# A change to a kernel

A Trainium2 kernel in raw Bass. Each change is traced through the code before it is run; then its result is given, and at the end why.

## The inputs

From the reference program:

~~~python
D_MODEL = 1024
BATCH = 1
SEQ = 512
DEPTH = 1
PLE_DIM = 256
D_MIX = D_MODEL
CONV_CH = D_MIX // 2
CONV_GROUPS = 8
CONV_WIDTH = 31
ATTN_WIDTH = D_MIX - CONV_CH
HEAD_DIM = 64
N_HEADS = ATTN_WIDTH // HEAD_DIM
ROT_DIM = HEAD_DIM // 4
ROPE_THETA = 500000.0
MOBA_BLOCK = 256
MOBA_TOPK = 3
Q_CHUNK = 16
N_GROUPS = 4
EXPERTS_PER_GROUP = 8
N_EXPERTS = N_GROUPS * EXPERTS_PER_GROUP
TOPK_IN_GROUP = 2
D_EXPERT = D_MODEL // 4
IN_COLS = 2 * CONV_CH + 3 * ATTN_WIDTH
EPS = 1e-6
kernel_name = 'hymba_conformer_moba_hmoe_block'
_drawn_inputs = setup_inputs
def setup_inputs(seed: int = 0) -> dict:
    key = jax.random.key(seed)
    ks = jax.random.split(key, 24)
    f32 = jnp.float32
    nrm = lambda k, shape, s: jax.random.normal(k, shape, f32) * s
    L = DEPTH
    return {
        'x': nrm(ks[0], (BATCH, SEQ, D_MODEL), 1.0),
        'p': nrm(ks[1], (DEPTH, BATCH, SEQ, PLE_DIM), 1.0),
        'g_mix': 1.0 + nrm(ks[2], (L, D_MODEL), 0.02),
        'w_in': nrm(ks[3], (L, D_MODEL, IN_COLS), D_MODEL ** -0.5),
        'w_dw': nrm(ks[4], (L, CONV_WIDTH, CONV_CH), CONV_WIDTH ** -0.5),
        'b_dw': nrm(ks[5], (L, CONV_CH), 0.02),
        'conv_ln_g': 1.0 + nrm(ks[6], (L, CONV_CH), 0.02),
        'conv_ln_b': nrm(ks[7], (L, CONV_CH), 0.02),
        'beta_conv': 1.0 + nrm(ks[8], (L, CONV_CH), 0.02),
        'beta_attn': 1.0 + nrm(ks[9], (L, ATTN_WIDTH), 0.02),
        'w_out': nrm(ks[10], (L, D_MIX, D_MODEL), D_MIX ** -0.5),
        'g_ffn': 1.0 + nrm(ks[11], (L, D_MODEL), 0.02),
        'w_group': nrm(ks[12], (L, D_MODEL, N_GROUPS), D_MODEL ** -0.5),
        'b_group': nrm(ks[13], (L, N_GROUPS), 0.01),
        'w_erouter': nrm(ks[14], (L, N_GROUPS, D_MODEL, EXPERTS_PER_GROUP), D_MODEL ** -0.5),
        'b_erouter': nrm(ks[15], (L, N_GROUPS, EXPERTS_PER_GROUP), 0.01),
        'w_gate': nrm(ks[16], (L, N_EXPERTS, D_MODEL, D_EXPERT), D_MODEL ** -0.5),
        'w_up': nrm(ks[17], (L, N_EXPERTS, D_MODEL, D_EXPERT), D_MODEL ** -0.5),
        'w_down': nrm(ks[18], (L, N_EXPERTS, D_EXPERT, D_MODEL), D_EXPERT ** -0.5),
        'g_ple': 1.0 + nrm(ks[19], (L, D_MODEL), 0.02),
        'w_ple_gate': nrm(ks[20], (L, D_MODEL, D_MODEL), D_MODEL ** -0.5),
        'b_ple_gate': nrm(ks[21], (L, D_MODEL), 0.02),
        'w_ple_proj': nrm(ks[22], (L, PLE_DIM, D_MODEL), PLE_DIM ** -0.5),
        'g_final': 1.0 + nrm(ks[23], (D_MODEL,), 0.02),
    }
def setup_inputs(seed=0):
    import zlib
    import numpy as np
    out = dict(_drawn_inputs(seed))
    spreads = {}
    factors = {'conv_ln_g': 10.525,
     'conv_ln_b': 11.102,
     'beta_conv': 11.3,
     'beta_attn': 10.546,
     'b_group': 31.334,
     'b_erouter': 34.079,
     'g_ple': 64.0,
     'b_ple_gate': 64.0,
     'g_final': 8.495,
     'g_ffn': 4.983}
    for name, (base, spread) in spreads.items():
        noise = np.random.default_rng([zlib.crc32(name.encode()), seed]).standard_normal(out[name].shape)
        drawn = base * np.exp(spread * noise) if base else spread * noise
        out[name] = __import__('jax').numpy.asarray(drawn.astype(out[name].dtype))
    for name, factor in factors.items():
        out[name] = (out[name] * factor).astype(out[name].dtype)
    return out
~~~

## The kernel

This version passes the check below. Parts that the changes do not touch are left out, as marked.

~~~python
from contextlib import ExitStack
import concourse.bass as bass
import concourse.mybir as mybir
import numpy as np
F32 = mybir.dt.float32
I32 = mybir.dt.int32
ALU = mybir.AluOpType
ACT = mybir.ActivationFunctionType
AX = mybir.AxisListType
P = 128
D = 1024
S = 512
TT = S // P
DK = D // P
# ... lines 15 to 18 left out
TAPS = 31
EPS = 1e-6
NG, NE, EG = 4, 32, 8
NR = NG + NE
F = 256
FK = F // P
CAP = 64
# ... lines 26 to 31 stand in the diff
C_MASK = 4 * P
# ... lines 33 to 43 stand in the diff
Q_BETA = CM * PM
Q_MIX, Q_FFN, Q_PLE = Q_BETA + CM, Q_BETA + CM + DK, Q_BETA + CM + 2 * DK
Q_RB = Q_BETA + CM + 3 * DK
Q_END = Q_RB + 1
def constants():
    c = np.zeros((P, C_END), np.float32)
    i = np.arange(P)
    c[:, C_ID:C_ID + P] = np.eye(P)
# ... lines 52 to 58 left out
    c[:, C_IOTA:C_IOTA + P] = i[None, :]
    c[:, C_MASK + S - P:C_MASK + S] = np.where(i[None, :] <= i[:, None], 0.0, -FAR)
    inv = np.power(np.float32(THETA), -np.arange(0, ROT, 2, dtype=np.float32) / np.float32(ROT))
    ang = np.arange(S, dtype=np.float32)[:, None] * inv[None, :]
    d = i % DH
    turned = d < ROT
    c[:, C_COS:C_COS + S] = np.where(turned[:, None], np.cos(ang).T[d % (ROT // 2)], 1.0)
# ... lines 66 to 75 stand in the diff
class Banks:
    def __init__(self, full, free):
        self.full, self.free = full, free
        self.place, self.count = {}, [0] * len(full)
    def use(self, name, bank):
        self.count[bank] += 1
        self.place[name] = (bank, self.count[bank])
    def bank(self, name):
# ... lines 84 to 94 left out
def plan_banks(banks):
    for k in range(DK):
# ... lines 97 to 135 left out
    for q in range(2 * TT):
        banks.use(("pgate", q), 4 + q % 4)
def build(nc, x, w_in, w_out, w_r, w_gate, w_up, w_down, w_pg, w_pp, pT, b_pg, g_final, prm, cst, out):
    ctx = ExitStack()
    with ctx:
        def sb(name, shape, dt=F32):
            return ctx.enter_context(nc.sbuf_tensor(name, shape, dt))
# ... lines 143 to 149 stand in the diff
        arena = sb("arena", [P, 14592])
        c = sb("c", [P, C_END])
        ones = sb("ones", [P, P])
        pr = sb("pr", [P, Q_END])
        wr = sb("wr", [P, DK, NR])
        lnr = sb("lnr", [P, S])
        mean_w = sb("mean_w", [P, P])
        sq = sb("sq", [P, 4, TT])
        ss = sb("ss", [P, 4, TT])
        rs = sb("rs", [P, 4, TT])
        gsq = sb("gsq", [P, TT])
        gss = sb("gss", [P, 2, TT])
        grs = sb("grs", [P, 2, TT])
        nmax = sb("nmax", [P, 2, 2])
        psum_p = sb("psum_p", [P, 2, 2])
        pinv = sb("pinv", [P, 2, 2])
# ... lines 166 to 180 stand in the diff
        logT = lnr[0:NR, :]
        mixc = mix[:, 0:CM * S].rearrange("p (m t) -> p m t", m=CM)
        mixa = mix[:, CM * S:2 * CM * S].rearrange("p (m t) -> p m t", m=CM)
        plep = mix[:, :].rearrange("p (t n) -> p t n", t=TT)
        hT = ar(0, DK * S).rearrange("p (k t) -> p k t", k=DK)
        prob = ar(0, 2048).rearrange("p (b h k) -> p b h k", b=2, h=2)
        probT = ar(2048, 2048).rearrange("p (b h k) -> p b h k", b=2, h=2)
        xg = ar(0, 2 * D).rearrange("p (b n) -> p b n", b=2)
        xgT = ar(2048, 2 * D).rearrange("p (b k t) -> p b k t", b=2, k=DK)
        qz = ar(4096, NH * S).rearrange("p (h t) -> p h t", h=NH)
        xn = ar(4096, TT * D).rearrange("p (t k n) -> p t k n", t=TT, k=DK)
        xn_rows = ar(4096, TT * D).rearrange("p (t n) -> p t n", t=TT)
        yb = ar(4096, 2 * D).rearrange("p (b n) -> p b n", b=2)
# ... lines 194 to 196 left out
        kT = ar(8192, CM * S).rearrange("p (m t) -> p m t", m=CM)
        wpp = ar(8192, PK * D).rearrange("p (k n) -> p k n", k=PK)
        vr = ar(10240, TT * CH).rearrange("p (t n) -> p t n", t=TT)
        pTs = ar(10240, PK * S).rearrange("p (k t) -> p k t", k=PK)
        onehot = ar(11264, 2 * TT * P).rearrange("p (j n) -> p j n", j=2 * TT)
        U = S + TAPS - 1
        u = ar(12288, CM * U).rearrange("p (m t) -> p m t", m=CM)
        sqa = ar(12288, CM * S).rearrange("p (m t) -> p m t", m=CM)
# ... lines 205 to 208 left out
        junk0 = mix[:, 0:D]
        junk = ar(12288, D)
        flat = [wring[:, s].rearrange("p a n -> p (a n)") for s in range(2)]
        win = [flat[i // 3][:, (i % 3) * 4096:(i % 3 + 1) * 4096].rearrange("p (k n) -> p k n", k=DK)
# ... lines 213 to 215 left out
        wpg = flat[0][:, 0:DK * D].rearrange("p (k n) -> p k n", k=DK)
        yg = flat[1][:, 0:8 * D].rearrange("p (j n) -> p j n", j=8)
        gfin = flat[1][:, 8 * D:9 * D]
        brow = flat[1][0:1, 9 * D:10 * D]
        sgate = flat[1][:, 10 * D:12 * D].rearrange("p (b n) -> p b n", b=4)
        up_w = [[wring[:, s, a, 0:4096].rearrange("p (w k n) -> p w k n", w=2, k=DK) for a in range(2)]
# ... lines 222 to 224 left out
        pb = [ctx.enter_context(nc.psum_tensor(f"bank{i}", [P, 512], F32)) for i in range(8)]
        banks = Banks([sem(f"bank_full{i}") for i in range(8)], [sem(f"bank_free{i}") for i in range(8)])
        plan_banks(banks)
        def bk(name):
            return pb[banks.bank(name)]
        def filled(ins, name):
            ins.then_inc(banks.full[banks.bank(name)], 1)
        def emptied(ins, name):
            ins.then_inc(banks.free[banks.bank(name)], 1)
# ... lines 234 to 239 left out
        pg_loaded = sem("pg_loaded")
# ... lines 241 to 262 left out
        rstep = sem("rstep")
        exp_in = sem("exp_in")
        exp_out = sem("exp_out")
        chosen = sem("chosen")
        list_in = sem("list_in")
        list_ready = sem("list_ready")
        list_full = sem("list_full")
        rounds_ready = sem("rounds_ready")
        up_loaded = [[sem(f"up_loaded{s}{a}") for a in range(2)] for s in range(2)]
# ... lines 272 to 277 stand in the diff
        up_done = sem("up_done")
        sil_ready = sem("sil_ready")
        hid_ready = sem("hid_ready")
        hidT_full = sem("hidT_full")
        hidT_ready = sem("hidT_ready")
        down_done = [sem(f"down_done{s}") for s in range(2)]
        ya_ready, yd_ready = sem("ya_ready"), sem("yd_ready")
        y_stored = [sem(f"y_stored{s}") for s in range(2)]
        yg_loaded = [sem(f"yg_loaded{t}") for t in range(TT)]
# ... lines 287 to 290 left out
        def wait(eng, s, v):
            if not isinstance(v, int) or v > 0:
                eng.wait_ge(s, v)
        def expert_rounds(eng, one_round, between):
            one_round(0, True)
            eng.wait_ge(rounds_ready, 1)
            n = eng.value_load(rounds[0:1, 0:1], min_val=1, max_val=S // CAP)
            with eng.If(n > 1):
                with eng.Fori(1, n) as r:
                    between(r)
                    one_round(r, False)
            return n
        def expert_pairs(eng, r, first, pair):
            if first:
                for s in range(2):
                    pair(s, s, s, 0, False)
            with eng.Fori(1 if first else 0, PAIRS // 2 - 1) as i:
                for s in range(2):
                    pair(r * PAIRS + 2 * i + s, 2 * i + s, s, r * (PAIRS // 2) + i, False)
            for s in range(2):
                pair(r * PAIRS + PAIRS - 2 + s, PAIRS - 2 + s, s, r * (PAIRS // 2) + PAIRS // 2 - 1, s == 1)
        block = ctx.enter_context(nc.Block())
        @block.sync
        def _(sp):
            for t in range(TT):
                sp.dma_start(xs[:, t, :], x[t * P:(t + 1) * P, :]).then_inc(x_loaded[t], 16)
            w_in_k = w_in.rearrange("(p k) n -> p k n", k=DK)
            for i in range(5):
                sp.dma_start(win[i], w_in_k[:, :, i * 512:(i + 1) * 512]).then_inc(win_loaded[i], 16)
            sp.dma_start(woc, w_out[0:CH, :].rearrange("(m p) n -> p m n", p=P)).then_inc(woc_loaded, 16)
            def load_up(s, e):
                for a in range(2):
                    for w, src in enumerate((w_gate, w_up)):
                        sp.dma_start(up_w[s][a][:, w],
                                     src[bass.ds(e + a, 1)].rearrange("e (p k) n -> p (e k) n", k=DK)
                                     ).then_inc(up_loaded[s][a], 16)
            def load_down(s, e):
                for a in range(2):
                    sp.dma_start(dn_w[s][a],
                                 w_down[bass.ds(e + a, 1)].rearrange("e (p k) n -> p (e k) n", k=FK)
                                 ).then_inc(dn_loaded[s][a], 16)
            banks.wait_full(sp, ("raw", 3))
            load_up(0, 0)
            load_down(0, 0)
            banks.wait_full(sp, ("raw", 7))
            sp.dma_start(woa, w_out[CH:2 * CH, :].rearrange("(m p) n -> p m n", p=P)).then_inc(woa_loaded, 16)
            banks.wait_full(sp, ("attn", CM - 1))
            sp.dma_start(wpp, w_pp.rearrange("(p k) n -> p k n", k=PK)).then_inc(ple_loaded, 16)
            sp.dma_start(pTs, pT.rearrange("(p k) n -> p k n", k=PK)).then_inc(ple_loaded, 16)
# ... lines 340 to 352 stand in the diff
                    for s in range(2):
                        sp.wait_ge(up_done, r * PAIRS + s - 1)
                        load_up(s, 2 * s)
                        sp.wait_ge(down_done[s], r * half)
                        load_down(s, 2 * s)
                with sp.Fori(1, half) as i:
                    for s in range(2):
                        n = r * PAIRS + 2 * i + s
                        sp.wait_ge(up_done, n - 1)
# ... lines 362 to 371 stand in the diff
                sp.wait_ge(o_ready, t + 1)
                sp.dma_start(out[t * P:(t + 1) * P, :], xn_rows[:, t, :]).then_inc(out_stored, 16)
            sp.wait_ge(out_stored, 16 * TT)
        @block.gpsimd
        def _(pool):
            qz_h = qz.rearrange("p (m h) t -> p m h t", h=2)
            banks.wait_full(pool, ("x", DK - 1))
# ... lines 379 to 383 left out
            for j in range(2 * CM):
# ... lines 385 to 388 left out
                pool.tensor_tensor(qraw[:, b, :], qraw[:, b, :], c[:, C_COS:C_COS + S], ALU.mult).then_inc(qcos_done, 1)
                pool.wait_ge(qcos_done, j + 1)
                banks.wait_emptied(pool, ("rot", j))
                if j < CM:
                    for hh in range(2):
# ... lines 394 to 396 left out
                        pool.tensor_tensor(qz[rows, 2 * j + hh, :], qraw[rows, b, :], qsin[rows, b, :],
                                           ALU.add).then_inc(rope_done, 1)
                else:
                    pool.tensor_tensor(kT[:, j - CM, :], qraw[:, b, :], qsin[:, b, :], ALU.add).then_inc(rope_done, 1)
            pool.wait_ge(rope_done, 3 * CM)
            for m in range(CM):
                pool.wait_ge(osq_ready, m + 1)
                pool.tensor_scalar(mixc[:, m, :], mixc[:, m, :], pr[:, m * PM + TAPS + 3:m * PM + TAPS + 4],
                                   None, ALU.mult).then_inc(mixc_ready, 1)
            for t in range(TT):
# ... lines 407 to 443 stand in the diff
            act.dma_start(c[:, C_MASK:C_END], cst[:, C_MASK:C_END]).then_inc(const_loaded, 16)
            act.dma_start(pr[:], prm).then_inc(prm_loaded, 16)
            act.dma_start(wr[:], w_r.rearrange("(p k) n -> p k n", k=DK)).then_inc(prm_loaded, 16)
            eps = c[:, C_EPS:C_EPS + 1]
            def mean_root(which, t, unused):
                act.activation(unused, xs[:, t, :], ACT.Square, accum_out=sq[:, which, t:t + 1]).then_inc(root_ready, 1)
                act.wait_ge(root_ready, 2 * (which * TT + t) + 1)
                act.activation(ss[:, which, t:t + 1], sq[:, which, t:t + 1], ACT.Sqrt, scale=1.0 / D, bias=eps).then_inc(root_ready, 1)
# ... lines 452 to 456 left out
            for k in range(1, DK, 2):
# ... lines 458 to 535 left out
            act.activation(rt[:, 0, :, 0:NG], rt[:, 0, :, 0:NG], ACT.Exp).then_inc(exp_out, 1)
            act.wait_ge(exp_in, 2)
            act.activation(sm[:, 6, :], sm[:, 6, :], ACT.Exp).then_inc(exp_out, 1)
            for q in range(2 * TT):
                ple_out(q)
            def pair(n, g, s, h, last):
                act.wait_ge(up_done, n + 1)
                wait(act, hid_ready, n - 1)
                act.activation(sil[:, s, :], pb[2 + s][:, 0:F], ACT.Silu).then_inc(sil_ready, 1)
                act.wait_ge(hidT_full, n + 1)
# ... lines 546 to 552 stand in the diff
                act.wait_ge(x2_ready, 2 * (t + 1))
                mean_root(2, t, junk)
            for q in range(2 * TT):
                banks.wait_full(act, ("pgate", q))
                if q >= 4:
                    act.wait_ge(x3_ready, 2 * (q - 3))
                emptied(act.activation(sgate[:, q % 4, :], bk(("pgate", q))[:], ACT.Sigmoid), ("pgate", q))
# ... lines 560 to 563 left out
        def _(dve):
# ... lines 565 to 572 left out
            def permuted(ap):
                return ap.rearrange("p (n k) -> p k n", k=DK)
# ... lines 575 to 577 left out
            def normal_rows(which, t):
                inverse(which, t)
                dve.tensor_scalar(xn[:, t], permuted(xs[:, t, :]), rs[:, which, t:t + 1], None, ALU.mult).then_inc(xn_ready, 1)
# ... lines 581 to 583 left out
            for k in range(0, DK, 2):
                banks.wait_full(dve, ("x", k))
                emptied(dve.tensor_scalar(hT[:, k, :], bk(("x", k))[:], pr[:, Q_MIX + k:Q_MIX + k + 1], None, ALU.mult), ("x", k))
            taps = [0]
            def glu(m):
# ... lines 589 to 592 left out
                emptied(dve.tensor_tensor(u[:, m, TAPS - 1:U], bk(("val", m))[:], sg[:, m, :], ALU.mult), ("val", m))
            def tap(m, j):
                for mm in (m, m + 1):
                    w = pr[:, mm * PM + j:mm * PM + j + 1]
                    if j == 0:
                        ins = dve.tensor_scalar(mixc[:, mm, :], u[:, mm, 0:S], w, pr[:, mm * PM + TAPS:mm * PM + TAPS + 1],
                                                ALU.mult, ALU.add)
                    else:
                        dve.wait_ge(tap_done, taps[0] - 1)
                        ins = dve.scalar_tensor_tensor(out=mixc[:, mm, :], in0=u[:, mm, j:j + S], scalar=w,
                                                       in1=mixc[:, mm, :], op0=ALU.mult, op1=ALU.add)
                    ins.then_inc(tap_done, 1)
                    taps[0] += 1
            def turn(j):
# ... lines 607 to 609 left out
                emptied(dve.tensor_tensor(qsin[:, j % 2, :], bk(("rot", j))[:], c[:, C_SIN:C_SIN + S], ALU.mult), ("rot", j))
# ... lines 611 to 636 left out
            for m in range(CM):
                dve.tensor_tensor(mixc[:, m, :], mixc[:, m, :], lnr[:], ALU.mult).then_inc(z_ready, 1)
# ... lines 639 to 649 left out
            def normalise(u_):
# ... lines 651 to 655 left out
                for hh in range(2):
                    dve.tensor_scalar(prob[:, b, hh, 0:n], prob[:, b, hh, 0:n], pinv[:, b, hh:hh + 1], None,
                                      ALU.mult).then_inc(prob_ready, 1)
            def attn_out(m):
                dve.wait_ge(sqa_ready, m + 1)
                emptied(dve.tensor_scalar(mixa[:, m, :], bk(("attn", m))[:], pr[:, Q_BETA + m:Q_BETA + m + 1], None,
                                          ALU.mult), ("attn", m))
# ... lines 663 to 677 left out
            def add_scaled(name, w, t, half):
                cols = xs[:, t, half * 512:(half + 1) * 512]
                emptied(dve.scalar_tensor_tensor(out=cols, in0=bk(name)[:], scalar=grs[:, w, t:t + 1], in1=cols,
                                                 op0=ALU.mult, op1=ALU.add), name)
                banks.wait_emptied(dve, name)
            def columns_out(kind, t, gains):
                for kh in range(2):
                    name = (kind, t, kh)
                    banks.wait_full(dve, name)
                    emptied(dve.tensor_tensor(
                        hT[:, 4 * kh:4 * kh + 4, t * P:(t + 1) * P], bk(name)[:].rearrange("p (k n) -> p k n", k=4),
                        pr[:, gains + 4 * kh:gains + 4 * kh + 4].rearrange("p (k n) -> p k n", n=1).broadcast_to([P, 4, P]),
                        ALU.mult), name)
            for q in range(2 * TT):
                t, half = q // 2, q % 2
                banks.wait_full(dve, ("outc", q))
                add_scaled(("outc", q), 0, t, half)
                banks.wait_full(dve, ("outa", q))
                add_scaled(("outa", q), 1, t, half)
                if half == 0 and t >= 1:
                    normal_rows(1, t - 1)
                if half == 1 and t >= 2:
# ... lines 700 to 704 left out
            def step(ins):
                n[0] += 1
                ins.then_inc(rstep, 1)
                dve.wait_ge(rstep, n[0])
            def wide(ap, k):
                return ap.rearrange("p (t n) -> p t n", n=1).broadcast_to([P, TT, k])
            def table(col, k):
                return c[:, col:col + k].rearrange("p (a n) -> p a n", a=1).broadcast_to([P, TT, k])
            def first_hot(out_ap, in_ap, top, scratch, weights, k):
                step(dve.tensor_tensor(scratch, in_ap, wide(top, k), ALU.is_equal))
                step(dve.tensor_tensor(scratch, scratch, table(weights, k), ALU.mult))
                step(dve.tensor_reduce(sm[:, 0, :], scratch, AX.X, ALU.max))
                step(dve.tensor_tensor(out_ap, scratch, wide(sm[:, 0, :], k), ALU.is_equal))
# ... lines 718 to 721 left out
            step(dve.tensor_reduce(sm[:, 1, :], grp, AX.X, ALU.max))
            dve.tensor_tensor(rt[:, 0, :, 0:NG], grp, wide(sm[:, 1, :], NG), ALU.subtract).then_inc(exp_in, 1)
            first_hot(rt[:, 1, :, 0:NG], grp, sm[:, 1, :], rt[:, 2, :, 0:NG], C_GRP, NG)
            step(dve.tensor_scalar(rt[:, 2, :, 0:NG], rt[:, 1, :, 0:NG], -1.0, FAR, ALU.add, ALU.mult))
            for t in range(TT):
                ins = dve.tensor_tensor(
                    rt[:, 3, t, :].rearrange("p (g e) -> p g e", g=NG), lg[:, t, NG:NR].rearrange("p (g e) -> p g e", g=NG),
                    rt[:, 2, t, 0:NG].rearrange("p (g e) -> p g e", e=1).broadcast_to([P, NG, EG]), ALU.add)
            step(ins)
            step(dve.tensor_reduce(sm[:, 2, :], rt[:, 3], AX.X, ALU.max))
            first_hot(hot[:, 0], rt[:, 3], sm[:, 2, :], rt[:, 4], C_RANK, NE)
            step(dve.tensor_scalar(rt[:, 4], hot[:, 0], -FAR, None, ALU.mult))
            step(dve.tensor_tensor(rt[:, 5], rt[:, 3], rt[:, 4], ALU.add))
            step(dve.tensor_reduce(sm[:, 3, :], rt[:, 5], AX.X, ALU.max))
            first_hot(hot[:, 1], rt[:, 5], sm[:, 3, :], rt[:, 4], C_RANK, NE)
# ... lines 737 to 754 stand in the diff
                if k == 0:
                    step(ins)
                else:
# ... lines 758 to 767 stand in the diff
            step(dve.tensor_scalar(over[:, 0:7], c[:, C_THR:C_THR + 7], cmax[:, 0:1], None, ALU.is_lt))
            step(dve.tensor_reduce(cmax[:, 1:2], over[:, 0:7], AX.X, ALU.add))
            dve.tensor_scalar(rounds[:], cmax[:, 1:2], 1.0, None, ALU.add).then_inc(rounds_ready, 1)
            def list_inputs(step):
                for k in range(2):
                    step(dve.tensor_scalar(sm[:, 16, :], sm[:, 12 + k, :], 0.0, None, ALU.is_lt))
                    step(dve.tensor_scalar(sm[:, 17, :], sm[:, 12 + k, :], float(CAP), None, ALU.is_ge))
                    step(dve.tensor_tensor(sm[:, 16, :], sm[:, 16, :], sm[:, 17, :], ALU.add))
                    step(dve.scalar_tensor_tensor(out=sm[:, 18, :], in0=sm[:, 10 + k, :], scalar=float(CAP),
                                                  in1=sm[:, 12 + k, :], op0=ALU.mult, op1=ALU.add))
                    step(dve.scalar_tensor_tensor(out=slot[:, :, k], in0=sm[:, 16, :], scalar=4.0 * S, in1=sm[:, 18, :],
                                                  op0=ALU.mult, op1=ALU.add))
                dve.tensor_tensor(
# ... lines 781 to 789 stand in the diff
            step(dve.tensor_tensor(sm[:, 4, :], sm[:, 4, :], sm[:, 5, :], ALU.mult))
            step(dve.reciprocal(sm[:, 20, :], sm[:, 4, :]))
            step(dve.tensor_tensor(sm[:, 21, :], sm[:, 20, :], sm[:, 6, :], ALU.mult))
            def x_out(n_, s):
                dve.wait_ge(xgT_full, n_ + 1)
                wait(dve, up_done, n_ - 1)
                for kh in range(2):
                    dve.tensor_tensor(
                        xgT[:, s, 4 * kh:4 * kh + 4, :], pb[kh][:].rearrange("p (k n) -> p k n", k=4),
                        pr[:, Q_FFN + 4 * kh:Q_FFN + 4 * kh + 4].rearrange("p (k n) -> p k n", n=1).broadcast_to([P, 4, P]),
                        ALU.mult).then_inc(xgT_ready, 1)
            def pair(n_, g, s, h, last):
                dve.wait_ge(sil_ready, n_ + 1)
                wait(dve, hidT_full, n_ - 1)
                dve.tensor_tensor(hid[:, s], sil[:, s, :].rearrange("p (n k) -> p k n", k=FK),
                                  pb[2 + s][:, F:2 * F].rearrange("p (n k) -> p k n", k=FK), ALU.mult).then_inc(hid_ready, 1)
# ... lines 806 to 812 stand in the diff
                expert_pairs(dve, r, first, pair)
            nb = n[0]
            def between(r):
                for k in range(2):
                    dve.tensor_scalar(sm[:, 12 + k, :], sm[:, 12 + k, :], -float(CAP), None, ALU.add).then_inc(rstep, 1)
                base = nb + (r - 1) * 12
                m = [2]
                dve.wait_ge(rstep, base + 2)
                def rs_step(ins):
                    m[0] += 1
                    ins.then_inc(rstep, 1)
# ... lines 824 to 831 stand in the diff
                for k in range(2):
                    dve.scalar_tensor_tensor(out=xs[:, t, :], in0=yg[:, 2 * t + k, :], scalar=sm[:, 20 + k, t:t + 1],
                                             in1=xs[:, t, :], op0=ALU.mult, op1=ALU.add).then_inc(x2_ready, 1)
                    dve.wait_ge(x2_ready, 2 * t + k + 1)
            for t in range(TT + 1):
                if t < TT:
                    normal_rows(2, t)
                if t >= 1:
                    columns_out("h3", t - 1, Q_PLE)
            x3 = 0
            for q in range(2 * TT):
                t, half = q // 2, q % 2
                name = ("pgate", q)
                cols = slice(half * 512, (half + 1) * 512)
                banks.wait_emptied(dve, name)
                dve.tensor_tensor(sgate[:, q % 4, :], sgate[:, q % 4, :], plep[:, t, cols], ALU.mult).then_inc(x3_ready, 1)
                x3 += 1
                dve.wait_ge(x3_ready, x3)
                dve.tensor_tensor(xs[:, t, cols], xs[:, t, cols], sgate[:, q % 4, :], ALU.add).then_inc(x3_ready, 1)
                x3 += 1
            dve.wait_ge(last_loaded, 32)
            for t in range(TT):
                inverse(3, t)
                dve.scalar_tensor_tensor(out=xn_rows[:, t, :], in0=xs[:, t, :], scalar=rs[:, 3, t:t + 1], in1=gfin,
                                         op0=ALU.mult, op1=ALU.mult).then_inc(o_ready, 1)
        @block.tensor
        def _(pe):
            pe.wait_ge(const_loaded, 32)
            pe.wait_ge(xn_ready, TT)
            for k in range(DK):
# ... lines 862 to 864 left out
            for k in range(DK):
                banks.wait_emptied(pe, ("x", k))
            def project(name, chunk, m):
                banks.wait_free(pe, name)
                for k in range(DK):
                    ins = pe.matmul(bk(name)[:], win[chunk][:, k, m * P:(m + 1) * P], hT[:, k, :],
                                    start=(k == 0), stop=(k == DK - 1))
# ... lines 872 to 899 left out
            def values(t):
                banks.wait_free(pe, ("v", t))
                for k in range(DK):
                    ins = pe.matmul(bk(("v", t))[:], hT[:, k, t * P:(t + 1) * P], win[4][:, k, :],
                                    start=(k == 0), stop=(k == DK - 1))
# ... lines 905 to 963 left out
            def out_part(name, t, half, src, w):
                banks.wait_free(pe, name)
                for m in range(CM):
                    ins = pe.matmul(bk(name)[:], src[:, m, t * P:(t + 1) * P], w[:, m, half * 512:(half + 1) * 512],
                                    start=(m == 0), stop=(m == CM - 1))
                filled(ins, name)
            def turn_rows(kind, t, first):
                pe.wait_ge(xn_ready, first + t + 1)
# ... lines 972 to 981 left out
            for q in range(2 * TT):
                t, half = q // 2, q % 2
                out_part(("outc", q), t, half, mixc, woc)
                out_part(("outa", q), t, half, mixa, woa)
                if half == 1 and t >= 1:
# ... lines 987 to 992 left out
            for k in range(DK):
                ins = pe.matmul(bk("logitT")[0:NR, :], wr[:, k, :], hT[:, k, :], start=(k == 0), stop=(k == DK - 1))
            filled(ins, "logitT")
            def ple(q):
                t, half = q // 2, q % 2
                banks.wait_free(pe, ("ple", q))
                for k in range(PK):
                    ins = pe.matmul(bk(("ple", q))[:], pTs[:, k, t * P:(t + 1) * P], wpp[:, k, half * 512:(half + 1) * 512],
# ... lines 1001 to 1013 left out
            for t in range(TT):
                for j in range(t + 1):
                    ins = pe.matmul(bk("rank")[:, t * NE:(t + 1) * NE], ones[:] if j < t else c[:, C_UP:C_UP + P],
                                    rt[:, 6, j, :], start=(j == 0), stop=(j == t))
            filled(ins, "rank")
            banks.wait_free(pe, "count")
            for t in range(TT):
                ins = pe.matmul(bk("count")[:, 0:NE], ones[:], rt[:, 6, t, :], start=(t == 0), stop=(t == TT - 1))
            filled(ins, "count")
            for q in range(4, 2 * TT):
# ... lines 1024 to 1030 stand in the diff
            token_list(pb[0]).then_inc(list_full, 1)
            def turn_tokens(n, s, h):
                if isinstance(n, int) and n == 0:
                    pe.wait_ge(list_ready, 1)
                else:
                    pe.wait_ge(xgT_ready, 2 * n)
                pe.wait_ge(gathered[s], 16 * h + 16)
                for k in range(DK):
                    ins = pe.transpose(pb[k // 4][:, k % 4 * P:(k % 4 + 1) * P], xg[:, s, k * P:(k + 1) * P], ident)
                ins.then_inc(xgT_full, 1)
            def pair(n, g, s, h, last):
                pe.wait_ge(xgT_ready, 2 * (n + 1))
                wait(pe, hid_ready, n - 1)
                for a in range(2):
                    pe.wait_ge(up_loaded[s][a], 32 * h + 32)
                for k in range(DK):
                    for a in range(2):
                        ins = pe.matmul(pb[2 + s][a * CAP:(a + 1) * CAP, :], xgT[:, s, k, a * CAP:(a + 1) * CAP],
                                        up_w[s][a][:, :, k, :], start=(k == 0), stop=(k == DK - 1))
                ins.then_inc(up_done, 1)
                if not last:
                    turn_tokens(n + 1, 1 - s, h + s)
                pe.wait_ge(hid_ready, n + 1)
                wait(pe, hidT_ready, n - 1)
                for k in range(FK):
                    ins = pe.transpose(pb[4 + s][:, k * P:(k + 1) * P], hid[:, s, k, :], ident)
                ins.then_inc(hidT_full, 1)
                pe.wait_ge(hidT_ready, n + 1)
                wait(pe, ya_ready, n)
                wait(pe, yd_ready, n)
                for a in range(2):
                    pe.wait_ge(dn_loaded[s][a], 16 * h + 16)
                for half in range(2):
                    for k in range(FK):
                        for a in range(2):
                            ins = pe.matmul(pb[6 + half][a * CAP:(a + 1) * CAP, :], hidT[:, s, k, a * CAP:(a + 1) * CAP],
                                            dn_w[s][a][:, k, half * 512:(half + 1) * 512], start=(k == 0), stop=(k == FK - 1))
                ins.then_inc(down_done[s], 1)
            def one_round(r, first):
                if first:
# ... lines 1071 to 1073 left out
                turn_tokens(r * PAIRS, 0, r * (PAIRS // 2))
                expert_pairs(pe, r, first, pair)
            def between(r):
                pe.wait_ge(list_in, r + 1)
                pe.wait_ge(xgT_ready, 2 * PAIRS * r)
                token_list(pb[0]).then_inc(list_full, 1)
                pe.wait_ge(list_ready, r + 1)
            total = expert_rounds(pe, one_round, between)
            pe.wait_ge(ya_ready, total * PAIRS)
            pe.wait_ge(yd_ready, total * PAIRS)
            def gate(q):
                t, half = q // 2, q % 2
                name = ("pgate", q)
                banks.wait_free(pe, name)
                for k in range(DK):
                    pe.matmul(bk(name)[:], hT[:, k, t * P:(t + 1) * P], wpg[:, k, half * 512:(half + 1) * 512],
                              start=(k == 0), stop=False)
                filled(pe.matmul(bk(name)[:], ones[0:1, :], brow[:, half * 512:(half + 1) * 512], start=False, stop=True), name)
            for t in range(TT + 1):
                if t < TT:
                    turn_rows("h3", t, 2 * TT)
                if t == 0:
                    pe.wait_ge(pg_loaded, 16 * DK // 2)
# ... lines 1097 to 1103 left out
def kernel(x, p, g_mix, w_in, w_dw, b_dw, conv_ln_g, conv_ln_b, beta_conv, beta_attn, w_out, g_ffn, w_group, b_group,
# ... lines 1105 to 1107 left out
    a = np.asarray
    by_channel = np.concatenate([a(w_dw)[0].T, a(b_dw)[0][:, None], a(conv_ln_g)[0][:, None], a(conv_ln_b)[0][:, None],
                                 a(beta_conv)[0][:, None]], axis=1).reshape(CM, P, PM)
    router_bias = np.concatenate([a(b_group)[0], a(b_erouter)[0].reshape(NE), np.zeros(P - NR, np.float32)])
    prm = np.concatenate([by_channel.transpose(1, 0, 2).reshape(P, CM * PM), a(beta_attn)[0].reshape(CM, P).T,
                          a(g_mix)[0].reshape(P, DK), a(g_ffn)[0].reshape(P, DK), a(g_ple)[0].reshape(P, DK),
# ... lines 1114 to 1127 left out
~~~

## The check

Each version is built for the chip and then run in the instruction-level simulator with its race detector on. The run must end, and the outputs must be finite and agree with the reference within bounds. A version can fail by a data race, a semaphore race, a deadlock, NaN or inf, wrong values, a read of memory that it has not written, or a refusal by the build. The simulator fills memory that was never written with NaN and refuses most reads of bytes that still belong to an earlier tile.

## Change 1, to the kernel above

~~~diff
--- before.py
+++ after.py
@@ -26,6 +26,7 @@
 PAIRS = NE // 2
 PD = 256
 PK = PD // P
+NOWHERE = 4 * S
 FAR = 3.0e38
 ROT, THETA = 16, 500000.0
 C_ID, C_UP, C_ROT, C_IOTA = 0, P, 2 * P, 3 * P
@@ -33,11 +34,11 @@
 C_COS = C_MASK + S
 C_SIN = C_COS + S
 C_RANK = C_SIN + S
-C_EXP = C_RANK + NE
-C_PAR = C_EXP + NE
+C_PAR = C_RANK + NE
 C_GRP = C_PAR + NE
 C_TOK = C_GRP + NG
-C_THR = C_TOK + TT
+C_ROW = C_TOK + TT
+C_THR = C_ROW + 2 * TT
 C_EPS = C_THR + 7
 C_END = C_EPS + 1
 PM = TAPS + 4
@@ -66,10 +67,11 @@
     c[:, C_SIN:C_SIN + S] = np.where(turned[:, None], np.sin(ang).T[d % (ROT // 2)], 0.0)
     e = np.arange(NE)
     c[:, C_RANK:C_RANK + NE] = NE - e
-    c[:, C_EXP:C_EXP + NE] = e
     c[:, C_PAR:C_PAR + NE] = e % 2
     c[:, C_GRP:C_GRP + NG] = NG - np.arange(NG)
     c[:, C_TOK:C_TOK + TT] = i[:, None] + P * np.arange(TT)[None, :]
+    tok = i[:, None] + P * np.arange(TT)[None, :]
+    c[:, C_ROW:C_ROW + 2 * TT] = (NOWHERE - tok[:, :, None] - S * np.arange(2)[None, None, :]).reshape(P, 2 * TT)
     c[:, C_THR:C_THR + 7] = CAP * np.arange(1, 8)
     c[:, C_EPS] = EPS
     return c
@@ -143,7 +145,7 @@
         def sem(name):
             return ctx.enter_context(nc.semaphore(name))
         rows_d = nc.dram_tensor("rows_d", [S, D], F32).ap()
-        y_d = nc.dram_tensor("y_d", [NE * S, D], F32).ap()
+        y_d = nc.dram_tensor("y_d", [2 * S, D], F32).ap()
         xs = sb("xs", [P, TT, D])
         mix = sb("mix", [P, 2 * CM * S])
         wring = sb("wring", [P, 2, 2, 3 * 2048])
@@ -166,15 +168,16 @@
         lg = sb("lg", [P, TT, NR])
         rt = sb("rt", [P, 8, TT, NE])
         hot = sb("hot", [P, 2, TT, NE])
-        tokhot = sb("tokhot", [P, TT, 2, PAIRS])
+        pairhot = sb("pairhot", [P, 2 * TT, PAIRS])
+        numhot = sb("numhot", [P, 2 * TT, 2, PAIRS])
         sm = sb("sm", [P, 24, TT])
         slot = sb("slot", [P, TT, 2])
         cmax = sb("cmax", [P, 2])
         over = sb("over", [P, 8])
         rounds = sb("rounds", [P, 1], I32)
-        rowid = sb("rowid", [P, TT, 2], I32)
-        tlist = sb("tlist", [P, PAIRS], I32)
+        tlist = sb("tlist", [P, 2, PAIRS], I32)
         tcur = sb("tcur", [P, 2], I32)
+        ycur = sb("ycur", [P, 2], I32)
         def ar(lo, n):
             return arena[:, lo:lo + n]
         ident = c[:, C_ID:C_ID + P]
@@ -272,6 +275,7 @@
         dn_loaded = [[sem(f"dn_loaded{s}{a}") for a in range(2)] for s in range(2)]
         pool_go = sem("pool_go")
         tcur_ready = sem("tcur_ready")
+        ycur_ready = sem("ycur_ready")
         gathered = [sem(f"gathered{s}") for s in range(2)]
         xgT_full = sem("xgT_full")
         xgT_ready = sem("xgT_ready")
@@ -340,13 +344,6 @@
             banks.wait_full(sp, ("outa", 2 * TT - 1))
             load_up(1, 2)
             load_down(1, 2)
-            def store(n, r, e, s):
-                sp.wait_ge(ya_ready, n + 1)
-                sp.wait_ge(yd_ready, n + 1)
-                y_e = y_d.rearrange("(e r c) n -> e r c n", e=NE, c=CAP)
-                for a in range(2):
-                    sp.dma_start(y_e[bass.ds(e + a, 1), bass.ds(r, 1)].rearrange("e r c n -> (e r c) n"),
-                                 yb[a * CAP:(a + 1) * CAP, s, :]).then_inc(y_stored[s], 16)
             def one_round(r, first):
                 half = PAIRS // 2
                 if not first:
@@ -362,10 +359,17 @@
                         load_up(s, 4 * i + 2 * s)
                         sp.wait_ge(down_done[s], r * half + i)
                         load_down(s, 4 * i + 2 * s)
-                        store(n - 2, r, 4 * i + 2 * s - 4, s)
-                for s in range(2):
-                    store(r * PAIRS + PAIRS - 2 + s, r, NE - 4 + 2 * s, s)
-            expert_rounds(sp, one_round, lambda r: None)
+            n = expert_rounds(sp, one_round, lambda r: None)
+            sp.wait_ge(down_done[0], n * (PAIRS // 2))
+            pg = w_pg.rearrange("(p k) n -> p k n", k=DK)
+            for k in range(0, DK, 2):
+                sp.dma_start(wpg[:, k:k + 2, :], pg[:, k:k + 2, :]).then_inc(pg_loaded, 16)
+            sp.wait_ge(down_done[1], n * (PAIRS // 2))
+            for s in range(2):
+                sp.wait_ge(y_stored[s], n * (8 * PAIRS))
+            y_rows = y_d.rearrange("(k t p) n -> p t k n", k=2, p=P)
+            for t in range(TT):
+                sp.dma_start(yg[:, 2 * t:2 * t + 2, :], y_rows[:, t]).then_inc(yg_loaded[t], 16)
             sp.dma_start(gfin, g_final.partition_broadcast(P)).then_inc(last_loaded, 16)
             sp.dma_start(brow, b_pg).then_inc(last_loaded, 16)
             for t in range(TT):
@@ -407,37 +411,42 @@
                 pool.wait_ge(xn_ready, TT + t + 1)
                 pool.dma_start(rows_d[t * P:(t + 1) * P, :], xn_rows[:, t, :]).then_inc(rows_stored, 16)
             pool.wait_ge(rows_stored, 16 * TT)
-            def gather(n, g, s, h, last):
+            def gather(n, g, s, h):
                 wait(pool, xgT_full, n - 1)
                 pool.sem_inc(pool_go, 1)
                 wait(pool, gathered[s], 16 * h)
                 pool.sem_inc(pool_go, 1)
-                pool.tensor_copy(tcur[:, s:s + 1], tlist[:, bass.ds(g, 1)]).then_inc(tcur_ready, 1)
+                pool.tensor_copy(tcur[:, s:s + 1], tlist[:, 0, bass.ds(g, 1)]).then_inc(tcur_ready, 1)
                 pool.wait_ge(tcur_ready, n + 1)
                 pool.sem_inc(pool_go, 1)
                 pool.indirect_dma_start(xg[:, s, :], None, rows_d,
                                         bass.IndirectOffsetOnAxis(ap=tcur[:, s:s + 1], axis=0)
                                         ).then_inc(gathered[s], 16)
+            def scatter(n, g, s, h):
+                pool.wait_ge(ya_ready, n + 1)
+                pool.sem_inc(pool_go, 1)
+                pool.wait_ge(yd_ready, n + 1)
+                pool.sem_inc(pool_go, 1)
+                wait(pool, y_stored[s], 16 * h)
+                pool.sem_inc(pool_go, 1)
+                pool.tensor_copy(ycur[:, s:s + 1], tlist[:, 1, bass.ds(g, 1)]).then_inc(ycur_ready, 1)
+                pool.wait_ge(ycur_ready, n + 1)
+                pool.sem_inc(pool_go, 1)
+                pool.indirect_dma_start(y_d, bass.IndirectOffsetOnAxis(ap=ycur[:, s:s + 1], axis=0), yb[:, s, :], None,
+                                        bounds_check=2 * S - 1, oob_is_err=False).then_inc(y_stored[s], 16)
             def one_round(r, first):
                 pool.wait_ge(list_ready, r + 1)
                 pool.sem_inc(pool_go, 1)
-                expert_pairs(pool, r, first, gather)
-            n = expert_rounds(pool, one_round, lambda r: None)
-            pool.wait_ge(down_done[0], n * (PAIRS // 2))
-            pool.sem_inc(pool_go, 1)
-            pg = w_pg.rearrange("(p k) n -> p k n", k=DK)
-            for k in range(0, DK, 2):
-                pool.dma_start(wpg[:, k:k + 2, :], pg[:, k:k + 2, :]).then_inc(pg_loaded, 16)
-            for s in range(2):
-                pool.wait_ge(y_stored[s], n * (16 * PAIRS))
-                pool.sem_inc(pool_go, 1)
-            pool.wait_ge(down_done[1], n * (PAIRS // 2))
-            pool.sem_inc(pool_go, 1)
-            for t in range(TT):
-                for k in range(2):
-                    pool.indirect_dma_start(yg[:, 2 * t + k, :], None, y_d,
-                                            bass.IndirectOffsetOnAxis(ap=rowid[:, t, k:k + 1], axis=0)
-                                            ).then_inc(yg_loaded[t], 16)
+                half = PAIRS // 2
+                for s in range(2):
+                    gather(r * PAIRS + s, s, s, r * half)
+                with pool.Fori(1, half) as i:
+                    for s in range(2):
+                        gather(r * PAIRS + 2 * i + s, 2 * i + s, s, r * half + i)
+                        scatter(r * PAIRS + 2 * i + s - 2, 2 * i + s - 2, s, r * half + i - 1)
+                for s in range(2):
+                    scatter(r * PAIRS + PAIRS - 2 + s, PAIRS - 2 + s, s, r * half + half - 1)
+            expert_rounds(pool, one_round, lambda r: None)
         @block.scalar
         def _(act):
             act.dma_start(c[:, 0:C_MASK], cst[:, 0:C_MASK]).then_inc(const_loaded, 16)
@@ -546,7 +555,7 @@
                 wait(act, down_done[s], h)
                 act.activation(hidT[:, s], pb[4 + s][:, 0:F].rearrange("p (k t) -> p k t", k=FK), ACT.Copy).then_inc(hidT_ready, 1)
                 act.wait_ge(down_done[s], h + 1)
-                wait(act, y_stored[s], 32 * h)
+                wait(act, y_stored[s], 16 * h)
                 act.activation(yb[:, s, 0:512], pb[6][:], ACT.Copy).then_inc(ya_ready, 1)
             expert_rounds(act, lambda r, first: expert_pairs(act, r, first, pair), lambda r: None)
             for t in range(TT):
@@ -737,18 +746,18 @@
             dve.tensor_tensor(rt[:, 6], hot[:, 0], hot[:, 1], ALU.add).then_inc(chosen, 1)
             dve.tensor_tensor(sm[:, 6, :], sm[:, 3, :], sm[:, 2, :], ALU.subtract).then_inc(exp_in, 1)
             for k in range(2):
-                dve.tensor_tensor(rt[:, 4], hot[:, k], table(C_EXP, NE), ALU.mult).then_inc(rstep, 1)
+                step(dve.tensor_tensor(rt[:, 5], hot[:, k], table(C_PAR, NE), ALU.mult))
+                dve.tensor_reduce(sm[:, 10 + k, :], rt[:, 5], AX.X, ALU.add).then_inc(rstep, 1)
                 n[0] += 1
-                step(dve.tensor_tensor(rt[:, 5], hot[:, k], table(C_PAR, NE), ALU.mult))
-                dve.tensor_reduce(sm[:, 8 + k, :], rt[:, 4], AX.X, ALU.add).then_inc(rstep, 1)
-                dve.tensor_reduce(sm[:, 10 + k, :], rt[:, 5], AX.X, ALU.add).then_inc(rstep, 1)
-                n[0] += 2
                 for t in range(TT):
-                    ins = dve.tensor_reduce(tokhot[:, t, k, :], hot[:, k, t, :].rearrange("p (g e) -> p g e", e=2), AX.X, ALU.add)
+                    ins = dve.tensor_reduce(pairhot[:, 2 * t + k, :], hot[:, k, t, :].rearrange("p (g e) -> p g e", e=2), AX.X, ALU.add)
                 step(ins)
-            step(dve.tensor_tensor(
-                tokhot[:].rearrange("p t k g -> p t (k g)"), tokhot[:].rearrange("p t k g -> p t (k g)"),
-                wide(c[:, C_TOK:C_TOK + TT], 2 * PAIRS), ALU.mult))
+            for k in range(2):
+                dve.tensor_tensor(numhot[:, k::2, 0, :], pairhot[:, k::2, :], wide(c[:, C_TOK:C_TOK + TT], PAIRS),
+                                  ALU.mult).then_inc(rstep, 1)
+                n[0] += 1
+            step(dve.tensor_tensor(numhot[:, :, 1, :], pairhot[:], c[:, C_ROW:C_ROW + 2 * TT].rearrange("p (j n) -> p j n", n=1)
+                                   .broadcast_to([P, 2 * TT, PAIRS]), ALU.mult))
             banks.wait_full(dve, "rank")
             for k in range(2):
                 ins = dve.tensor_tensor(rt[:, 4 + k], hot[:, k], bk("rank")[:, 0:TT * NE].rearrange("p (t n) -> p t n", t=TT), ALU.mult)
@@ -758,10 +767,6 @@
                     emptied(ins, "rank")
                     banks.wait_emptied(dve, "rank")
                 step(dve.tensor_reduce(sm[:, 12 + k, :], rt[:, 4 + k], AX.X, ALU.add))
-            for k in range(2):
-                step(dve.scalar_tensor_tensor(out=sm[:, 14 + k, :], in0=sm[:, 8 + k, :], scalar=float(S), in1=sm[:, 12 + k, :],
-                                              op0=ALU.mult, op1=ALU.add))
-                step(dve.tensor_copy(rowid[:, :, k], sm[:, 14 + k, :]))
             banks.wait_full(dve, "count")
             emptied(dve.tensor_reduce(cmax[:, 0:1], bk("count")[:, 0:NE], AX.X, ALU.max), "count")
             banks.wait_emptied(dve, "count")
@@ -781,9 +786,13 @@
                     onehot, c[:, C_IOTA:C_IOTA + P].rearrange("p (a n) -> p a n", a=1).broadcast_to([P, 2 * TT, P]),
                     slot[:].rearrange("p t k -> p (t k)").rearrange("p (j n) -> p j n", n=1).broadcast_to([P, 2 * TT, P]),
                     ALU.is_equal).then_inc(list_in, 1)
+            def list_out():
+                dve.tensor_copy(tlist[:, 0, :], pb[0][:, 0:PAIRS])
+                dve.tensor_scalar(tlist[:, 1, :], pb[0][:, PAIRS:2 * PAIRS], -1.0, float(NOWHERE), ALU.mult,
+                                  ALU.add).then_inc(list_ready, 1)
             list_inputs(step)
             dve.wait_ge(list_full, 1)
-            dve.tensor_copy(tlist[:], pb[0][:, 0:PAIRS]).then_inc(list_ready, 1)
+            list_out()
             dve.wait_ge(exp_out, 2)
             step(dve.tensor_reduce(sm[:, 4, :], rt[:, 0, :, 0:NG], AX.X, ALU.add))
             step(dve.tensor_scalar(sm[:, 5, :], sm[:, 6, :], 1.0, None, ALU.add))
@@ -806,7 +815,7 @@
                 if not last:
                     x_out(n_ + 1, 1 - s)
                 dve.wait_ge(down_done[s], h + 1)
-                wait(dve, y_stored[s], 32 * h)
+                wait(dve, y_stored[s], 16 * h)
                 dve.tensor_copy(yb[:, s, 512:D], pb[7][:]).then_inc(yd_ready, 1)
             def one_round(r, first):
                 x_out(r * PAIRS, 0)
@@ -824,8 +833,8 @@
                     dve.wait_ge(rstep, base + m[0])
                 list_inputs(rs_step)
                 dve.wait_ge(list_full, r + 1)
-                dve.wait_ge(tcur_ready, r * PAIRS)
-                dve.tensor_copy(tlist[:], pb[0][:, 0:PAIRS]).then_inc(list_ready, 1)
+                dve.wait_ge(ycur_ready, r * PAIRS)
+                list_out()
             expert_rounds(dve, one_round, between)
             for t in range(TT):
                 dve.wait_ge(yg_loaded[t], 32)
@@ -1024,7 +1033,7 @@
                 ple(q)
             def token_list(bank):
                 for j in range(2 * TT):
-                    ins = pe.matmul(bank[:, 0:PAIRS], onehot[:, j, :], tokhot[:, j // 2, j % 2, :],
+                    ins = pe.matmul(bank[:, 0:2 * PAIRS], onehot[:, j, :], numhot[:, j].rearrange("p a g -> p (a g)"),
                                     start=(j == 0), stop=(j == 2 * TT - 1))
                 return ins
             pe.wait_ge(list_in, 1)
~~~

### Trace

1. The diff, in order.
   - Constants: `NOWHERE = 4 * S` is 2048. `C_EXP` goes, and `C_ROW` (8 columns) enters before `C_THR`.
   - `y_d` shrinks from `[NE * S, D]` to `[2 * S, D]`.
   - SBUF: `tokhot` and `rowid` go. `pairhot`, `numhot` and `ycur` come, and `tlist` doubles.
   - Semaphore `ycur_ready` is new.
   - SP loses `store`. It gains the `wpg` loads and the `yg` loads (`pg_loaded`, `yg_loaded`).
   - Pool gains `scatter` on `y_stored`, `ya_ready`, `yd_ready` and `ycur_ready`. It loses the `wpg` loads and the `yg` gathers.
   - ACT and DVE pairs wait `y_stored[s]` at `16 * h` instead of `32 * h`.
   - DVE routing builds `pairhot` and `numhot`, drops the row ids and adds `list_out`. `between` waits `ycur_ready`.
   - PE `token_list` writes `bank[:, 0:2 * PAIRS]`.

2. Space, in bytes per partition.
   - xs 16384, mix 16384, wring 98304 and arena 58368 give 189440.
   - c is 2136 floats: RANK at 2048, then 32+32+4+4+8+7+1. That is 8544, giving 197984.
   - ones 512, pr 676, wr 1152, lnr 2048 and mean_w 512 give 202884.
   - The small statistics add 320: 203204. lg 576, rt 4096 and hot 1024 give 208900.
   - pairhot 512, numhot 1024, sm 384, slot 32, cmax 8, over 32, rounds 4, tlist 128, tcur 8 and ycur 8 give 211040.
   - The Trainium skill's SBUF page gives about 208 KiB usable, so the listed tensors fit with about 1,800 to spare.

3. Is the row arithmetic right? Column 2t+k of `C_ROW` holds 2048 - tok - 512k, and `numhot[:, j, 1, :]` takes j = 2t+k. A filled slot of `token_list` sums to 2048 - row. `list_out` computes `-1.0 * value + 2048`, which is row = 512k + tok, from 0 to 1023. An empty slot sums to 0 and yields 2048, above `bounds_check=2 * S - 1`, and `oob_is_err=False` is passed. Token 0 with k=0 gives 2048 - 2048 = 0, distinct from an empty slot's 2048. The values are small integers held in F32.

4. Do the DVE steps order the new buffers? For k=0, `step` writes `rt[:, 5]`, the reduce into `sm[:, 10]` adds one, and the four pairhot reduces end in `step(ins)`, so `n` and `rstep` agree. The two token products each add one with `n[0] += 1`, and the row product is stepped. PE reads `numhot` only after `pe.wait_ge(list_in, 1)`, which comes later on DVE. `nb` is read from the updated `n[0]`, and `between` still makes 2 + 10 = 12 increments.

5. `list_out` has two DVE instructions, with the increment on the second. Both read `pb[0]` and write separate halves of `tlist`. The vector queue is strict FIFO, and PE's next write to `pb[0]` waits `list_ready`. PE's 32 output columns lie within one bank.

6. Could `tlist` be overwritten early? `dve.wait_ge(ycur_ready, r * PAIRS)` asks for all 16r row copies. The token copies precede them on Pool, each closed by `pool.wait_ge(tcur_ready, n + 1)`. All old reads are therefore finished.

7. Pool's loop, with `half` = 8.
   - Gathers 0 and 1 come first. At i=1: gather 2, scatter 0 (h=0), gather 3, scatter 1.
   - At i=4: gather 8, scatter 6 with h=3, waiting `y_stored[0]` at 48.
   - At i=7: gathers 14 and 15, scatters 12 and 13. The tail does scatters 14 and 15 with h=7.
   - Does gather n block the scatter it precedes? It needs `xgT_full` n-1, reached when PE has turned tokens n-2, whose gather was issued earlier. Scatter n-2 then needs `ya_ready` and `yd_ready` at n-1, which depend on pair n-2 only. No cycle arises here.

8. Is `yb` protected? Pair n on slot s writes after `y_stored[s]` reaches 16h, meaning h scatters of that slot have landed. Each scatter adds 16, so the change from 32h is matched. `ycur[:, s]` is rewritten only after the same count. Scatters n and n+1 may overlap in time, but valid rows are distinct, since each (token, k) belongs to one pair and one round.

9. SP's tail. `down_done[0]` at 8n frees `flat[0]` for `wpg`. Four DMAs give `pg_loaded` 64, and PE waits `16 * DK // 2` = 64. `down_done[1]` at 8n frees `flat[1]`. `y_stored[s]` waits `n * (8 * PAIRS)` = 128n, and 8 scatters of 16 per round give exactly 128n. `y_rows` maps row 512k + 128t + p to `[p, t, k]`, so `yg[:, 2t+k]` receives the proper row.

10. Do the `yg_loaded` counts agree? Before, two gathers per t (`for k in range(2)`) each ended `.then_inc(yg_loaded[t], 16)`, for 32. Now `sp.dma_start(yg[:, 2 * t:2 * t + 2, :], y_rows[:, t]).then_inc(yg_loaded[t], 16)` is one DMA per t. For t=0 the semaphore goes from 0 to 16, and the same happens for t=1 to 3, since each has its own semaphore.
    The consumer is an unaltered context line at the end of the diff: `dve.wait_ge(yg_loaded[t], 32)`. The skill's DMA page says an HWDGE transfer takes its semaphore to 16 in total, whatever number of engines carries it. The Pool increments that supplied the other 16 are deleted, and no other printed line increments `yg_loaded`.

11. Consequence: DVE stops at t=0 with 16 against 32. `x2_ready` never rises, so ACT stops at `act.wait_ge(x2_ready, 2 * (t + 1))`, PE lacks `xn_ready` for `h3`, and SP stops at `sp.wait_ge(o_ready, t + 1)`. Nothing later can release them.

12. Weighing: indexing, slot reuse and scatter counts close. The newest risk, two dynamic scatters in flight into `y_d`, writes disjoint rows. The wait of 32 against a single increment of 16 is certain on every schedule, so the forecast is a hang after the expert rounds.

Verdict before the run: it deadlocks (chance of passing: 3 in 100).

### Result

The version deadlocked.

~~~text
DeadlockException: Deadlock detected!
simulate(): machine quiescent with 19 timeline(s) still parked — deadlock:
  core 0 I-1108: parked on SemWait { wait: SyncWait { sync_type: semaphore, id: 191, ant_name: Some("x2_ready"), wait_mode: sem_ge_imm, wait_value: Some(2), wait_reg: None }, receive_overhead_ns: 8 }
  core 0 I-2098: parked on SemWait { wait: SyncWait { sync_type: semaphore, id: 187, ant_name: Some("yg_loaded0"), wait_mode: sem_ge_imm, wait_value: Some(32), wait_reg: None }, receive_overhead_ns: 7 }
[cut]
~~~

## Trying a fix

Step 10 found this fault. The message shows `yg_loaded0` parked at `wait_value: Some(32)`, which is the DVE wait on `yg_loaded[t]`, and `x2_ready` parked at 2, which is ACT waiting behind it. The repair must match the wait to the single 16 of each load.

~~~diff
--- before.py
+++ after.py
@@ -838,5 +838,5 @@
             expert_rounds(dve, one_round, between)
             for t in range(TT):
-                dve.wait_ge(yg_loaded[t], 32)
+                dve.wait_ge(yg_loaded[t], 16)
                 for k in range(2):
                     dve.scalar_tensor_tensor(out=xs[:, t, :], in0=yg[:, 2 * t + k, :], scalar=sm[:, 20 + k, t:t + 1],
~~~

Each `yg_loaded[t]` receives one increment of 16 from its one DMA, so a wait of 16 is met only when both k rows have landed. The `pg_loaded` and `y_stored` totals already agree. What the hang hid is the tail: the values that the strided `y_rows` load brings into `yg`, and the work that reads `yg` and what the `gfin` and `brow` loads bring. The `gfin` and `brow` loads write other columns of `flat[1]` after `down_done[1]`, so the remaining risk is modest. Chance of passing: 85 in 100.

The patched version passed the check.

The run confirms that a wait of 16 lets DVE go on and that the tail gives right values; the patched version was not run on a chip. The patch cures the fault, since 16 now means that both `k` rows have landed, and it gives up no overlap and no part of the change. Two SP loads per `t`, one per `k` and each adding 16, would instead suit the wait of 32.

## Why change 1 failed

The Trainium skill's DMA page gives the rule: a completed DMA of this kind raises its semaphore by 16 in all, however many engines carry it. Before the change, two Pool gathers per `t`, issued inside `for k in range(2)`, supplied the full count. A chip would be harmed too, since no instruction supplies the other 16 and the wait never ends; not run on one.

The trace in hindsight. The forecast of a deadlock was right, and step 10 decided it. Step 11's ACT and DVE stops match the two printed parked waits; its PE and SP stops are not in the printed part of the message.

Step 7 is false where it says the two ready counts "depend on pair n-2 only". On PE, a pair that is not the last of its round first calls `turn_tokens(n + 1, 1 - s, h + s)`, so scatter n-2 also depends on gather n-1; scatter 0, for example, needs gather 1. That gather is issued earlier on Pool, so no cycle follows.

Recounted and sound: 211040 bytes, 64 for `pg_loaded`, 128n for `y_stored`. The patched version passed with the routing, the scatters and the `y_rows` load as the change wrote them, so the hang hid no second fault that this check finds.

To carry over. When several DMAs are merged into one or moved to another queue, recount the increments on each completion semaphore per trip and compare them with every wait on it, including waits in code that the diff leaves unaltered.
